# A change to a kernel

A Trainium2 kernel in Tile. Each change is traced through the code before it is run; then its result is given, and at the end why.

## The inputs

From the reference program:

~~~python
D_MODEL = 1024
BATCH = 1
SEQ = 256
DEPTH = 2
ROPE_THETA = 500000.0
ROPE_FRACTION = 4
NORM_EPS = 1e-6
Q_BLOCK = 128
H_A = 4
DH_A = 64
H_B = 4
DK_B = 128
DV_B = 128
CONV_B = 4
CHUNK_B = 64
H_C = 8
Q_LORA_C = 256
KV_LORA_C = 128
NOPE_C = 64
ROPE_C = 32
V_C = 64
H_D = 8
DH_D = 64
DIL_GROUPS = ((128, 1), (512, 4), (2048, 16))
N_DIL = 3
D_BLOCK = 128
N_BRANCH = 4
BRANCH_W = 512
DEEPNORM_ALPHA = (2.0 * DEPTH) ** 0.25
DEEPNORM_BETA = (8.0 * DEPTH) ** -0.25
IN_SPLITS = (
    H_A * 2 * DH_A, H_A * 2 * DH_A, H_A * 2 * DH_A,
    H_B * DK_B, H_B * DK_B, H_B * DV_B, H_B, H_B,
    Q_LORA_C, KV_LORA_C, ROPE_C,
    3 * N_DIL * H_D * DH_D,
    N_BRANCH * BRANCH_W,
    N_BRANCH * D_MODEL,
)
D_IN = sum(IN_SPLITS)
kernel_name = 'hybrid_gated_diff_delta_mla_dilated'
~~~

The reference program's inputs, by name, type and shape:

~~~text
x: float32 [1, 256, 1024]
c: float32 [1, 1024]
positions: int32 [1, 256]
w_ada: float32 [2, 1024, 3072]
b_ada: float32 [2, 3072]
w_in: float32 [2, 1024, 14248]
conv_b: float32 [2, 4, 1536]
a_log: float32 [2, 4]
dt_bias: float32 [2, 4]
out_norm_b: float32 [2, 128]
lambda_q1: float32 [2, 64]
lambda_k1: float32 [2, 64]
lambda_q2: float32 [2, 64]
lambda_k2: float32 [2, 64]
subln_g: float32 [2, 128]
q_norm_c: float32 [2, 256]
w_uq: float32 [2, 256, 768]
kv_norm_c: float32 [2, 128]
w_ukv: float32 [2, 128, 1024]
w_br: float32 [2, 4, 512, 1024]
w_out: float32 [2, 1024, 1024]
ln_g: float32 [2, 1024]
ln_b: float32 [2, 1024]
~~~

## The kernel

This version passes the check below. Parts that the changes do not touch are left out, as marked.

~~~python
import math
from contextlib import ExitStack
import numpy as np
import concourse.bass as bass
import concourse.tile as tile
from concourse import mybir
from concourse._compat import with_exitstack
F32 = mybir.dt.float32
F32R = mybir.dt.float32r
BF16 = mybir.dt.bfloat16
U8 = mybir.dt.uint8
I32 = mybir.dt.int32
# ... lines 13 to 16 left out
P = 128
DM = 1024
S = 256
DEPTH = 2
# ... lines 21 to 23 left out
THETA = 500000.0
LEVELS = (16, 32)
# ... lines 26 to 57 stand in the diff
    for name, n in (("c", 8), ("b_ada", 48), ("conv", 96), ("subln", 2), ("onorm", 2),
                    ("qn", 4), ("kvn", 2), ("lam", 8)):
# ... lines 60 to 63 left out
CF = {}
# ... lines 65 to 79 left out
        lo, hi = CF[name]
# ... lines 81 to 107 left out
def _layout(a):
    f32 = np.float32
    L = DEPTH
    out = {}
    out["x"] = np.ascontiguousarray(a["x"][0].reshape(2, P, DM).transpose(1, 0, 2))
    out["pos"] = np.ascontiguousarray(a["positions"][0].reshape(2, P).T)
    w = a["w_ada"].reshape(L, 4, 2, P, 3, DM)
    cols = [w[..., 0:2, q * UW:(q + 1) * UW].reshape(L, 4, 2, P, 512) for q in range(4)]
# ... lines 116 to 136 stand in the diff
    out["wukv"] = np.ascontiguousarray(w.transpose(0, 3, 1, 2, 4)).reshape(L, 2, P, 512)
    sm = np.zeros((P, NSM), f32)
    def put(name, v):
        lo, hi = SM[name]
        sm[:v.shape[0], lo:hi] = v.reshape(v.shape[0], hi - lo)
    put("c", a["c"][0].reshape(8, P).T)
# ... lines 143 to 160 left out
def kernel_body(ctx: ExitStack, tc: tile.TileContext, d, out, dbg=None, nlayers=DEPTH):
    nc = tc.nc
    V, A, T, G = nc.vector, nc.scalar, nc.tensor, nc.gpsimd
    def pool(name, bufs, **kw):
        return ctx.enter_context(tc.tile_pool(name=name, bufs=bufs, **kw))
    cpool = pool("cpool", 1)
# ... lines 167 to 172 left out
    s2 = pool("s2", 2)
# ... lines 174 to 176 left out
    def slab(which, shape, name):
        free = int(np.prod(shape[1:]))
        assert free <= 512, (name, shape)
        t = slabs[which].tile([P, 512], F32, tag="slab", name=name)[:shape[0], 0:free]
        if len(shape) == 3:
            t = t.rearrange("p (a b) -> p a b", b=shape[2])
        elif len(shape) == 4:
            t = t.rearrange("p (a b c) -> p a b c", b=shape[2], c=shape[3])
        return t
    def bank(which, shape, name):
        return banks[which].tile(shape, F32, tag=which, name=name)
    def fl(a):
        return a.rearrange("p a b -> p (a b)")
# ... lines 190 to 197 left out
    n0 = CF["tri"][0]
    nc.sync.dma_start(cf[:, 0:n0], d["cf"][:, 0:n0])
    def smc(name, i=0, n=1):
        lo = SM[name][0]
        return sm[:, lo + i:lo + i + n]
    def cfc(name, i=0):
        lo = CF[name][0] + i * P
        return cf[:, lo:lo + min(P, CF[name][1] - lo)]
    ident = cfc("ident")
    cb = cpool.tile([P, NCB], BF16, name="cb")
    cu = cpool.tile([P, 2, P], U8, name="cu")
# ... lines 209 to 211 left out
    maskb = cb[:, 1408:1536]
    negh = cpool.tile([P, 16], F32, name="negh")
# ... lines 214 to 221 stand in the diff
        a = V.tensor_scalar(bt, src, bias, None, ALU.add)
        b = G.tensor_tensor(dst, bt, negh[:, 0:n], ALU.pow)
        if mark:
            marks[f"eps{mark}"], marks[f"pow{mark}"] = a, b
    cth = cpool.tile([P, 8], F32, name="cth")
    A.activation(cth, smc("c", 0, 8), AF.Tanh, scale=0.5)
# ... lines 228 to 238 left out
    gateb = [None] * DEPTH
# ... lines 240 to 263 left out
        acc = slab("b", [P, 512], f"ada0{g}")
# ... lines 265 to 272 left out
        acc = slab("b", [P, 512], f"ada{l}{g}")
# ... lines 274 to 287 left out
    rt = {}
    def load_constants():
# ... lines 290 to 328 left out
        for lo, n in ((0, 8), (8, 16)):
            cc = cpool.tile([P, 2, 2, n], F32, name=f"cc{n}")
            ss = cpool.tile([P, 2, 2, n], F32, name=f"ss{n}")
# ... lines 332 to 335 left out
        lo = SM["lam"][0]
# ... lines 337 to 339 left out
        T.matmul(lps, ones, lamp, start=True, stop=True)
        lame = cpool.tile([P, 2, DEPTH], F32, name="lame")
        A.activation(lame, lps.rearrange("p (a b) -> p a b", a=2), AF.Exp)
        V.tensor_tensor(nlam, lame[:, 1, :], lame[:, 0, :], ALU.subtract)
        for l in range(DEPTH):
# ... lines 345 to 357 stand in the diff
        flat = []
        for i in insts:
            flat += i if isinstance(i, (list, tuple)) else [i]
# ... lines 361 to 374 stand in the diff
        mv = tiny.tile([P, 2], F32, tag="bnmv", name=f"bnmv{name}")
        V.bn_aggr(mv, fl(st))
        rs = tiny.tile([P, 1], F32, tag="bnrs", name=f"bnrs{name}")
        rstd(rs, mv[:, 1:2], EPS, 1, "ln", name)
        return mv[:, 0:1], rs
    def normalise(dst, src, t, st, name):
        mu, rs = ln_end(st, name)
        nmr = tiny.tile([P, 1], F32, tag="nmr", name=f"nmr{name}")
        marks[f"nmr{name}"] = V.scalar_tensor_tensor(nmr, mu, -1.0, rs, ALU.mult, ALU.mult)
        for u in range(4):
            A.activation(dst[u][:, t, :], src[u][:, t, :], AF.Identity, scale=rs, bias=nmr)
# ... lines 386 to 392 stand in the diff
        mx = tiny.tile([P, 1], F32, tag="mx", name=f"mx_{name}", bufs=6)
        V.tensor_tensor_reduce(out=dst, in0=sc, in1=mask, scale=-1.0, scalar=3.0e38, op0=ALU.add, op1=ALU.min,
                               accum_out=mx)
        A.activation(dst, dst, AF.Exp, scale=-1.0, bias=mx, accum_out=ssum)
    def pair_scores(lhs, rhs, t, tag, name, nb):
        n = P * (t + 1)
        if nb == 1:
            sc2 = bank("sc", [P, 2, n], f"sc_{name}")
            sc = [sc2[:, m, :] for m in range(2)]
        else:
            sc = [bank("sc", [P, n], f"sc{m}_{name}") for m in range(2)]
        for m in range(2):
            T.matmul(sc[m], lhs(m, t), rhs(m, n), start=True, stop=True)
        pr = slab(tag, [P, 2, n], f"pr_{name}")
        sm_ = tiny.tile([P, 2], F32, tag="smx", name=f"smx_{name}", bufs=6)
        for m in range(2):
            softmax(pr[:, m, :], sm_[:, m:m + 1], sc[m], caus[:, (1 - t) * P:2 * P], f"{name}{m}")
        V.reciprocal(sm_, sm_)
        return pr, sm_
    def causal_transpose(prs, m, tag, name):
        pt = bank("pt", [P, 3, P], f"pt_{name}")
        for i, (t, b) in enumerate(((0, 0), (1, 0), (1, 1))):
            T.transpose(pt[:, i, :], prs[t][:, m, b * P:(b + 1) * P], ident)
        pT = slab(tag, [P, 3, P], f"pT_{name}")
        A.copy(pT, pt)
        return pT
    deferred = []
# ... lines 420 to 465 stand in the diff
            for k in range(nk):
                wh, wl = w[f](k * P, P) if len(w) == 2 else w[0](k * UW + f * P, P)
                T.matmul(ps[:, f, :], wh, hh(k), start=(k == 0), stop=False)
                T.matmul(ps[:, f, :], wh, hl(k), start=False, stop=False)
# ... lines 470 to 490 stand in the diff
    streams = []
    def step_streams():
        for st in list(streams):
            st["credit"] += st["rate"]
            while st["credit"] >= 1.0:
# ... lines 496 to 506 left out
    def start(key, gen):
        st = {"gen": gen, "rate": RATE[key], "credit": 0.0}
        streams.append(st)
        return st
    def finish(st):
        while st in streams:
            advance(st)
    def add(srcs, fn):
# ... lines 515 to 527 stand in the diff
            return L.hl[:, k, :]
        def h_part(ts, ks):
            todo_ = [(k, t) for k in ks for t in ts]
            nt = len(ts)
            acts = []
            for c0 in range(0, len(todo_), 4):
                part = todo_[c0:c0 + 4]
                pt = bank("sc", [P, 4, P], f"hT{l}{ts[0]}{part[0][0]}")
                for i, (k, t) in enumerate(part):
                    T.transpose(pt[:, i, :], L.xn[k // 2][:, t, (k % 2) * P:(k % 2 + 1) * P], ident)
                for i in sorted({k // 2 for k, _ in part}):
                    for j in [j for j in range(0, 4, nt) if part[j][0] // 2 == i]:
                        k = part[j][0]
                        dst = L.hf[i][:, k % 2, ts[0] * P:(ts[-1] + 1) * P]
                        src = pt[:, j:j + nt, :].rearrange("p a b -> p (a b)")
# ... lines 543 to 547 left out
                    sl = (slice(None), slice(2 * i, 2 * i + 2), slice(ts[0] * P, (ts[-1] + 1) * P))
                    marks[f"hl{l}{i}"] = split(L.hh[sl], L.hl[sl], L.hf[i][:, :, sl[2]])
                    acts.append(marks["hi"])
            if l > 0:
                in_order(*acts)
            marks[f"h{l}{ks[0] // 2}"] = acts
        def layer_start(w):
# ... lines 555 to 562 stand in the diff
                xs = load_x(d["x"], "x0")
                L.xn = [slab("b", [P, 2, UW], f"xn{l}{u}") for u in range(4)]
                for t in range(2):
                    st = ln_begin(f"a{l}{t}")
# ... lines 567 to 623 stand in the diff
            def fn(w):
                if u == 0:
                    L.qkv = [[slab("b", [P, 2, 4, 64], f"bT{i}{cc}_{l}") for cc in range(2)] for i in range(3)]
                ps = feat_proj(w, hh, hl, 8, f"b{u}_{l}")
                y = slab("b", [P, 2, S], f"cy{u}_{l}")
                for j in range(2):
                    tl = 2 * u + j
                    wc = lambda tap: smc("conv", (l * 12 + tl) * 4 + tap)
                    A.activation(y[:, j, :], ps[:, j, :], AF.Copy, scale=wc(3))
                    for tap in (2, 1, 0):
                        sh = 3 - tap
                        V.scalar_tensor_tensor(y[:, j, sh:S], ps[:, j, 0:S - sh], wc(tap), y[:, j, sh:S],
                                               ALU.mult, ALU.add)
                th = slab("b", [P, 2, S], f"cth{u}_{l}")
                A.activation(th, y, AF.Tanh, scale=0.5)
                for j in range(2):
                    tl = 2 * u + j
                    for cc in range(2):
                        v_ = lambda a: a[:, j, cc * P:(cc + 1) * P].rearrange("p (c i) -> p c i", i=64)
                        V.scalar_tensor_tensor(L.qkv[tl // 4][cc][:, :, tl % 4, :], v_(th), 1.0, v_(y),
                                               ALU.add, ALU.mult)
                if u == 5:
                    L.sb = start("b", branch_b())
# ... lines 647 to 891 left out
        def do_cq(ps):
            L.pcq = ps
            L.sc = start("c", branch_c())
        def branch_c():
            ps, ckv = L.pcq, L.ckv
# ... lines 897 to 903 stand in the diff
            wukv = [slab("q", [P, 512], f"wukv{b}_{l}") for b in range(2)]
# ... lines 905 to 907 left out
                nc.sync.dma_start(wukv[b], d["wukv"][l, b])
# ... lines 909 to 915 stand in the diff
            rope(kpe, ckv[:, :, 128:160].unsqueeze(2), 1, 16, f"kpe{l}")
            yield
            ptc = bank("pt", [P, 2, S], f"ptc{l}")
            for t in range(2):
                for k in range(2):
                    T.transpose(ptc[:, k, t * P:(t + 1) * P], cns[t][:, k * P:(k + 1) * P], ident)
# ... lines 922 to 968 left out
            for hp in range(4):
                prs = []
                for t in range(2):
                    pr, rs = pair_scores(lambda m, t: qT[hp][:, m, t * P:(t + 1) * P],
# ... lines 973 to 979 left out
                po = bank("pt", [P, S], f"cpo{hp}_{l}")
                hs = lambda m: slice((2 * hp + m) * 64, (2 * hp + m + 1) * 64)
                for m in range(2):
                    T.matmul(po[64 * m:64 * m + 64, :], vC[0][:, hs(m)], fl(pTs[m][:, 0:2, :]), start=True, stop=False)
# ... lines 984 to 1008 stand in the diff
                    V.scalar_tensor_tensor(pr[:, 0, :], pr[:, 0, :], rs[:, 0:1], pr[:, 1, :], ALU.mult, ALU.add)
                    prs.append(pr)
                yield
# ... lines 1012 to 1018 stand in the diff
                for t in range(2):
                    A.copy(oas[t][:, h, :], po[:, t, :])
            for t in range(2):
                oa = oas[t]
                sq = slab("d", [P, 4, P], f"sqa{t}_{l}")
                A.activation(sq, oa, AF.Square, scale=128.0 ** -0.5)
                ra = tiny.tile([P, 4], F32, tag="ra", name=f"ra{t}_{l}")
                V.tensor_reduce(ra, sq, AX.X, ALU.add)
                rstd(ra, ra, EPS, 4, "a")
                V.tensor_tensor(oa, oa, ra.unsqueeze(2).to_broadcast([P, 4, P]), ALU.mult)
            yield
            L.oT[0] = [slab("o", [P, 2, S], f"oT0{i}_{l}") for i in range(2)]
            for t in range(2):
                pt = bank("pt", [P, 4, P], f"aot{t}_{l}")
                for h in range(4):
                    T.transpose(pt[:, h, :], oas[t][:, h, :], ident)
                for i in range(2):
                    A.activation(L.oT[0][i][:, :, t * P:(t + 1) * P], pt[:, 2 * i:2 * i + 2, :], AF.Copy,
# ... lines 1037 to 1061 stand in the diff
                for t in range(2):
                    nm = f"{hv}{hp}{m}{t}_{l}"
                    tt = slice(t, S, 2)
                    sc = bank("sc", [P, 512], f"dsc{nm}")
                    T.matmul(sc[:, 0:256], qkv[0, 0][r, hp, tt], qkv[1, 0][r, hp, :], start=True, stop=True)
# ... lines 1067 to 1069 left out
                    pr = slab("d", [P, 512], f"prd{nm}")
# ... lines 1071 to 1076 left out
            for hp in range(2):
                PTs = []
                for m in range(2):
# ... lines 1080 to 1082 left out
                    for t in range(2):
                        pt = bank("pt", [P, 4, P], f"dpt{hv}{hp}{m}{t}_{l}")
# ... lines 1085 to 1087 left out
                        A.copy(PT[t], pt)
                    PTs.append(PT)
                yield
                po = bank("pt", [P, S], f"dpo{hv}{hp}_{l}")
                for t in range(2):
# ... lines 1093 to 1099 stand in the diff
            bh, bl = [None, None], [None, None]
            mgs = {}
            def do_z(u):
                def fn(w):
                    if u == 0:
                        for st in {0: [L.sa], 1: [L.sb], 2: [L.sc], 3: L.sd}[n]:
                            finish(st)
                    ps = feat_proj(w, hh, hl, 8, f"z{n}{u}_{l}")
                    th = slab("p", [P, 2, S], f"zth{n}{u}_{l}")
                    A.activation(th, ps, AF.Tanh, scale=0.5)
                    V.scalar_tensor_tensor(fl(th), fl(th), 1.0, fl(ps), ALU.add, ALU.mult)
                    V.tensor_tensor(th, th, L.oT[n][u], ALU.mult)
                    bh[u] = slab("p", [P, 2, S], f"bh{n}{u}_{l}").bitcast(F32R)
                    bl[u] = slab("p", [P, 2, S], f"bl{n}{u}_{l}").bitcast(F32R)
# ... lines 1114 to 1155 stand in the diff
                    yield from ada_steps(l_, g)
            L.sada = start("ada", steps())
# ... lines 1158 to 1167 left out
        def do_out(w):
            finish(L.sada)
# ... lines 1170 to 1182 stand in the diff
                L.xn = [slab("b", [P, 2, UW], f"xn{l + 1}{u}") for u in range(4)]
                L.xd = dpool.tile([P, 2, DM], F32, tag="xd", name=f"xd{l + 1}")
# ... lines 1185 to 1203 stand in the diff
                mu, rs = ln_end(st, f"p{l}{t}")
                if more:
                    st = ln_begin(f"a{l + 1}{t}")
                for u in range(4):
# ... lines 1208 to 1210 left out
                    if more:
                        V.bn_stats(st[:, u, :], v_)
                        nc.sync.dma_start(L.xd[:, t, u * UW:(u + 1) * UW], v_)
                    else:
                        nc.sync.dma_start(out[t * P:(t + 1) * P, u * UW:(u + 1) * UW], v_)
                if more:
                    normalise(L.xn, xr, t, st, f"a{l + 1}{t}")
# ... lines 1218 to 1224 stand in the diff
        lay = layer_items(l, lay)
    todo = [i for i, (srcs, _) in enumerate(items) if srcs is not None]
    order = list(todo)
# ... lines 1228 to 1235 left out
    for i, (srcs, fn) in enumerate(items):
        if srcs is not None and i not in ready:
            prefetch(i)
        later = [j for j in order if j > i][:AHEAD]
        while later and i + 1 not in starts and any(j in starts for j in later):
            later.pop()
        after = i == 0 or i + 1 in starts
        if later and not after:
            prefetch(later[-1])
# ... lines 1245 to 1254 stand in the diff
    import concourse.bacc as bacc
    from concourse.bass_utils import run_bass_kernel_spmd
    arrays = _layout({k: np.asarray(v) for k, v in inputs.items()})
    nc = bacc.Bacc("TRN2", target_bir_lowering=False, num_devices=1)
    d = {k: nc.dram_tensor(f"in_{k}", v.shape, mybir.dt.from_np(v.dtype), kind="ExternalInput").ap()
# ... lines 1260 to 1265 left out
~~~

## The check

Each version is built for the chip and then run in the instruction-level simulator with its race detector on. The run must end, and the outputs must be finite and agree with the reference within bounds. A version can fail by a data race, a semaphore race, a deadlock, NaN or inf, wrong values, a read of memory that it has not written, or a refusal by the build. The simulator fills memory that was never written with NaN and refuses most reads of bytes that still belong to an earlier tile. Tile gives a tile its slot at its first write; tiles of one tag take their slots in the order in which the code first writes them, while other ready work may be reordered; a deadlock over slots is found when the kernel is built.

## Change 1, to the kernel above

~~~diff
--- before.py
+++ after.py
@@ -26,32 +26,42 @@
 OFF = dict(qa=0, ka=512, va=1024, qb=1536, kb=2048, vb=2560, beta=3072, decay=3076,
            cq=3080, ckv=3336, kpe=3464, qkvd=3496, z=8104, merge=10152)
 UW = 256
+TW = 512
 SLABS = {"b": 20, "q": 14, "c": 4, "d": 6, "tk": 2, "hf": 4, "p": 8, "o": 6}
 BANKS = {"mm": 3, "b": 2, "sc": 2, "pt": 1}
 W_RAW, W_HI, W_LO = 4, 4, 4
 AHEAD = 2
-HT1 = 3
 FIRST_POOL = (0, 1, 2, 3)
 NEARLY = 4
 EARLY_POOL = (0, 1, 2, 3)
 RATE = {"b": 1.0, "c": 2.0, "a": 1.0, "d": 1.0, "ada": 0.7}
-START_VECTOR = ((0, 0), (1, 0), (1, 1), (3, 1))
 def _unit_columns():
     units, where = [], {}
-    def add(name, start, n, feat):
-        where[name] = len(units)
-        for u in range(0, n, UW):
-            units.append((start + u, min(UW, n - u), feat))
-    add("ckv", OFF["ckv"], 160, False)
-    add("b", OFF["qb"], 1536, True)
-    add("cq", OFF["cq"], 256, False)
-    add("a", OFF["qa"], 1536, False)
-    add("d", OFF["qkvd"], 4608, False)
+    def add(name, ranges, feat=False):
+        where.setdefault(name, []).append(len(units))
+        units.append((ranges, feat))
+    d_ = lambda s, g, hv: (OFF["qkvd"] + ((s * 3 + g) * 2 + hv) * UW, UW)
+    add("first", [(OFF["cq"], 416), (OFF["beta"], 8)])
+    for i in range(3):
+        add("a", [(OFF["qa"] + TW * i, TW)])
+    for i in range(6):
+        add("b", [(OFF["qb"] + UW * i, UW)], True)
+    add("dv", [d_(2, 0, 0), d_(2, 0, 1)])
+    for hv in range(2):
+        for pair in DPAIRS:
+            add(f"d{hv}", [d_(s, g, hv) for s, g in pair])
     for n in range(4):
-        add(f"z{n}", OFF["z"] + 512 * n, 512, True)
-        add(f"m{n}", OFF["merge"] + 1024 * n, 1024, True)
-    return units, where
-UNITS, WHERE = _unit_columns()
+        for i in range(2):
+            add(f"z{n}", [(OFF["z"] + 512 * n + UW * i, UW)], True)
+        for i in range(2):
+            add(f"m{n}", [(OFF["merge"] + 1024 * n + TW * i, TW)])
+    pieces, o = [], 0
+    for ranges, feat in units:
+        pieces.append(range(o, o + (2 if feat else 4)))
+        o += len(pieces[-1])
+    return units, where, pieces
+DPAIRS = (((0, 0), (0, 1)), ((0, 2), (1, 0)), ((1, 1), (1, 2)), ((2, 1), (2, 2)))
+UNITS, WHERE, PIECES = _unit_columns()
 SM = {}
 def _small_layout():
     o = 0
@@ -116,21 +126,20 @@
     cols += [w[..., 2, b * 512:(b + 1) * 512] for b in range(2)]
     out["wada"] = np.ascontiguousarray(np.stack(cols, 1).transpose(0, 1, 2, 4, 3, 5))
     w_in = a["w_in"].reshape(L, 8, P, -1)
-    wi = np.zeros((L, len(UNITS), 2, P, 1024), f32)
-    for u, (c0, n, feat) in enumerate(UNITS):
-        cols = np.zeros((L, 8, P, UW), f32)
-        cols[..., :n] = w_in[..., c0:c0 + n]
-        if u == WHERE["ckv"]:
-            cols[..., n:n + 8] = w_in[..., OFF["beta"]:OFF["beta"] + 8]
+    wi = np.zeros((L, PIECES[-1][-1] + 1, P, 1024), f32)
+    for (ranges, feat), pc in zip(UNITS, PIECES):
+        cols = np.concatenate([w_in[..., c0:c0 + n] for c0, n in ranges], -1)
+        n = cols.shape[-1]
         if feat:
-            wi[:, u] = cols.reshape(L, 8, P, 2, P).transpose(0, 3, 2, 1, 4).reshape(L, 2, P, 1024)
+            wi[:, pc[0]:pc[-1] + 1] = cols.reshape(L, 8, P, 2, P).transpose(0, 3, 2, 1, 4).reshape(L, 2, P, 1024)
         else:
-            wi[:, u] = cols.reshape(L, 2, 4, P, UW).transpose(0, 1, 3, 2, 4).reshape(L, 2, P, 1024)
+            wi[:, pc[0]:pc[-1] + 1, :, 0:2 * n] = (cols.reshape(L, 4, 2, P, n).transpose(0, 1, 3, 2, 4)
+                                                   .reshape(L, 4, P, 2 * n))
     out["win"] = wi
-    w = a["w_br"].reshape(L, 4, 4, P, 4, UW)
-    out["wbr"] = np.ascontiguousarray(w.transpose(0, 1, 4, 3, 2, 5)).reshape(L, 4, 4, P, 1024)
-    w = a["w_out"].reshape(L, 2, 4, P, 4, UW)
-    out["wout"] = np.ascontiguousarray(w.transpose(0, 4, 1, 3, 2, 5)).reshape(L, 4, 2, P, 1024)
+    w = a["w_br"].reshape(L, 4, 2, 2, P, 2, TW)
+    out["wbr"] = np.ascontiguousarray(w.transpose(0, 1, 5, 2, 4, 3, 6)).reshape(L, 4, 2, 2, P, 1024)
+    w = a["w_out"].reshape(L, 4, 2, P, 2, TW)
+    out["wout"] = np.ascontiguousarray(w.transpose(0, 4, 1, 3, 2, 5)).reshape(L, 2, 4, P, 1024)
     w = a["w_uq"].reshape(L, 2, P, 768)
     out["wuq"] = np.ascontiguousarray(w.reshape(L, 2, P, 4, 192).transpose(0, 3, 2, 1, 4))
     w = a["w_ukv"].reshape(L, P, 8, 2, 64)
@@ -214,8 +223,6 @@
     G.memset(negh, -0.5)
     ones = cpool.tile([P, P], F32, name="ones")
     G.memset(ones, 1.0)
-    zero = cpool.tile([P, P], BF16, name="zero")
-    G.memset(zero, 0.0)
     marks = {}
     def rstd(dst, src, bias, n, tag, mark=None):
         bt = tiny.tile([P, n], F32, tag=f"rsb{tag}", name=f"rsb{tag}")
@@ -345,13 +352,13 @@
             li = 0.8 - 0.6 * math.exp(-0.3 * l)
             V.tensor_scalar(nlam[:, l:l + 1], nlam[:, l:l + 1], -li, None, ALU.add)
             V.tensor_scalar(subs[:, l:l + 1], smc("subln", l), 1.0 - li, None, ALU.mult)
-    def rope(dst, src, nh, n, name):
-        cc, ss = rt[n]
-        tmp = s2.tile([P, 2, nh, 2 * n], F32, tag="ropet", name=f"ropet_{name}")
-        ccb = cc.rearrange("p t a n -> p t (a n)").unsqueeze(2).to_broadcast([P, 2, nh, 2 * n])
-        ssb = ss.rearrange("p t a n -> p t (a n)").unsqueeze(2).to_broadcast([P, 2, nh, 2 * n])
-        V.tensor_tensor(tmp[:, :, :, 0:n], src[:, :, :, n:2 * n], ssb[:, :, :, 0:n], ALU.mult)
-        V.tensor_tensor(tmp[:, :, :, n:2 * n], src[:, :, :, 0:n], ssb[:, :, :, n:2 * n], ALU.mult)
+    def rope(dst, src, nh, n, name, t=None):
+        cc, ss = (a.rearrange("p t a n -> p t (a n)") for a in rt[n])
+        shape = [P, 2, nh, 2 * n] if t is None else [P, nh, 2 * n]
+        tmp = s2.tile(shape, F32, tag="ropet", name=f"ropet_{name}")
+        ccb, ssb = ((a.unsqueeze(2) if t is None else a[:, t].unsqueeze(1)).to_broadcast(shape) for a in (cc, ss))
+        V.tensor_tensor(tmp[..., 0:n], src[..., n:2 * n], ssb[..., 0:n], ALU.mult)
+        V.tensor_tensor(tmp[..., n:2 * n], src[..., 0:n], ssb[..., n:2 * n], ALU.mult)
         V.tensor_tensor(dst, src, ccb, ALU.mult)
         V.tensor_tensor(dst, dst, tmp, ALU.add)
     def in_order(*insts):
@@ -361,14 +368,6 @@
         for a, b in zip(flat, flat[1:]):
             tc.add_manual_dep(getattr(b, "ins", b), getattr(a, "ins", a).name, mybir.DependencyInfo(mybir.DependencyClass.NoSync, mybir.DependencyReason.SCHED_ONLY),
                               reason="order of issue")
-    def start_order():
-        m = marks
-        in_order(m["his00"], m["mod00"], m["h00"], m["his10"], m["his20"], m["his30"])
-        in_order(m["acc0"][7], m["los00"], m["hl00"], m["los10"])
-        in_order(m["acc2"][4], m["hl01"], m["acc2"][5])
-        in_order(m["acc3"][7], m["hl03"])
-        in_order(m["q0"][35], m["sum01"], m["q0"][36])
-        in_order(m["q1"][23], m["sum02"], m["q1"][24])
     def ln_begin(name):
         return tiny.tile([P, 4, 6], F32, tag="bnst", name=f"bnst{name}", bufs=3)
     def ln_end(st, name):
@@ -386,7 +385,7 @@
     def split(hi, lo, src, eng=V):
         marks["hi"] = A.copy(hi, src)
         if eng is G:
-            parts = (tuple(v[:, j:j + 512] for v in (lo, src, hi)) for j in range(0, src.shape[-1], 512))
+            parts = (tuple(v[:, j:min(j + 512, v.shape[-1])] for v in (lo, src, hi)) for j in range(0, src.shape[-1], 512))
             return [G.tensor_tensor(a, b, c.bitcast(F32), ALU.subtract) for a, b, c in parts]
         return [V.tensor_tensor(lo, src, hi.bitcast(F32), ALU.subtract)]
     def softmax(dst, ssum, sc, mask, name):
@@ -420,46 +419,62 @@
     def flush():
         while deferred:
             deferred.pop(0)()
+    def flush_but_last():
+        while len(deferred) > 1:
+            deferred.pop(0)()
     def natural(a, k, t):
         return a[:, k, t * P:(t + 1) * P]
     def parity(a, k, t):
         return a[:, k, :].rearrange("p (m t) -> p t m", t=2)[:, t, :]
     def load_w(src, name, place=None, eng=V):
+        n = src.shape[-1]
         w = wraw.tile([P, 1024], F32, tag="wr", name=f"wr{name}")
-        nc.sync.dma_start(w, src)
+        nc.sync.dma_start(w[:, 0:n], src)
         if place is None:
             width = 1024
             hi = [whp.tile([P, 1024], F32R, tag="wh", name=f"wh{name}")]
             lo = [wlp.tile([P, 1024], F32R, tag="wl", name=f"wl{name}")]
         else:
-            width = 512
+            width = n // 2
             hi = [slab(place(), [P, 512], f"wh{name}_{j}").bitcast(F32R) for j in range(2)]
             lo = [slab(place(), [P, 512], f"wl{name}_{j}").bitcast(F32R) for j in range(2)]
         marks[f"lo{name}"], marks[f"hi{name}"] = [], []
         for j, (a, b) in enumerate(zip(hi, lo)):
-            marks[f"lo{name}"] += split(a, b, w[:, j * width:(j + 1) * width], eng)
+            m = min(n, width)
+            marks[f"lo{name}"] += split(a[:, 0:m], b[:, 0:m], w[:, j * width:j * width + m], eng)
             marks[f"hi{name}"].append(marks["hi"])
-        def get(c0, n):
-            return tuple(a[c0 // width][:, c0 % width:c0 % width + n] for a in (hi, lo))
+        def get(c0, m):
+            return tuple(a[c0 // width][:, c0 % width:c0 % width + m] for a in (hi, lo))
         return get
     def spare():
         keys = ["q"] * 14 + ["d"] * 2
         return lambda: keys.pop(0)
-    def token_mm(ps, w, ah, al_, t, ks, first, last):
+    def token_mm(ps, w, ah, al_, t, p, first=False, last=False):
+        n = ps.shape[-1]
         ins = []
-        for k in ks:
-            wh, wl = w[k // 4]((k % 4) * UW, UW)
+        for i in range(2):
+            k = 2 * p + i
+            wh, wl = w[p](i * n, n)
             a, b = ah(k, t), al_(k, t)
-            ins.append(T.matmul(ps, a, wh, start=(k == first), stop=False))
-            ins.append(T.matmul(ps, b, wh, start=False, stop=False))
-            ins.append(T.matmul(ps, a, wl, start=False, stop=(k == last)))
+            ins.append(T.matmul(ps, a, wh, start=(first and i == 0), stop=False))
+            ins.append(T.matmul(ps, a, wl, start=False, stop=False))
+            ins.append(T.matmul(ps, b, wh, start=False, stop=(last and i == 1)))
         return ins
-    def token_proj(w, hh, hl, name, sel=natural):
-        ps = bank("mm", [P, 2, UW], name)
-        for t in range(2):
-            token_mm(ps[:, t, :], w, lambda k, t: sel(hh, k, t), lambda k, t: sel(hl, k, t), t, range(8), 0, 7)
-        flush()
-        return ps
+    SKEW = {4: ((0, 0), (1, 0), (0, 1), (2, 0), (1, 1), (3, 0), (2, 1), (3, 1)),
+            2: ((0, 0), (1, 0), (0, 1), (1, 1))}
+    def token_unit(w, ah, al_, name, done):
+        np_ = len(w)
+        ps = [None, None]
+        for p, t in SKEW[np_]:
+            if p == 0:
+                ps[t] = bank("mm", [P, TW], f"{name}{t}")
+            token_mm(ps[t], w, ah, al_, t, p, p == 0, p == np_ - 1)
+            if (p, t) == (1, 0):
+                flush()
+            if p == np_ - 1:
+                done(t, ps[t])
+                if t == 1:
+                    flush_but_last()
     def feat_proj(w, hh, hl, nk, name):
         ps = bank("mm", [P, 2, S], name)
         for f in range(2):
@@ -470,21 +485,22 @@
                 T.matmul(ps[:, f, :], wl, hh(k), start=False, stop=(k == nk - 1))
         flush()
         return ps
-    def rotated_transpose(dst, ps, scale, name):
-        tk = slab("tk", [P, 2, UW], f"tk{name}")
-        tv = tk.rearrange("p t (h n) -> p t h n", n=64)
-        pv = ps.rearrange("p t (h n) -> p t h n", n=64)
-        A.copy(tv[:, :, :, 16:64], pv[:, :, :, 16:64])
-        rope(tv[:, :, :, 0:16], pv[:, :, :, 0:16], 4, 8, name)
+    def rotated_transpose(dsts, scales, ps, t, name):
+        tk = slab("tk", [P, 8, 64], f"tk{name}")
+        pv = ps.rearrange("p (h n) -> p h n", n=64)
+        A.copy(tk[:, :, 16:64], pv[:, :, 16:64])
+        rope(tk[:, :, 0:16], pv[:, :, 0:16], 8, 8, name, t)
+        tf = fl(tk)
         def rest():
-            pt = bank("mm", [P, 2, S], f"tu_{name}")
-            for pr in range(2):
-                for t in range(2):
-                    T.transpose(pt[:, pr, t * P:(t + 1) * P], tk[:, t, pr * P:(pr + 1) * P], ident)
-            if scale == 1.0:
-                A.copy(dst, pt)
-            else:
-                A.mul(dst, pt, scale)
+            pt = bank("mm", [P, 4, P], f"tu_{name}")
+            for pr in range(4):
+                T.transpose(pt[:, pr, :], tf[:, pr * P:(pr + 1) * P], ident)
+            for j, (dst, scale) in enumerate(zip(dsts, scales)):
+                o, i = dst[:, :, t * P:(t + 1) * P], pt[:, 2 * j:2 * j + 2, :]
+                if scale == 1.0:
+                    A.copy(o, i)
+                else:
+                    A.mul(o, i, scale)
         deferred.append(rest)
     items = []
     starts = []
@@ -515,13 +531,17 @@
         items.append((srcs, fn))
     class Layer:
         pass
-    def first_halves(l):
-        return [d["win"][l, WHERE[n] + i, h] for n, i in (("ckv", 0), ("cq", 0), ("a", 0), ("a", 1)) for h in range(2)]
+    def pieces(l, name, i=0):
+        u = WHERE[name][i]
+        n = 1024 if UNITS[u][1] else 2 * sum(n for _, n in UNITS[u][0])
+        return [d["win"][l, q, :, 0:n] for q in PIECES[u]]
+    def first_pieces(l):
+        return pieces(l, "first") + pieces(l, "a", 0)
     def layer_items(l, prev):
         L = Layer()
         L.oT = {}
         def units(name, i=0):
-            return [d["win"][l, WHERE[name] + i, h] for h in range(2)]
+            return pieces(l, name, i)
         def hh(k):
             return L.hh[:, k, :]
         def hl(k):
@@ -555,8 +575,10 @@
             L.hh = hpool.tile([P, 8, S], F32R, tag="hh", name=f"hh{l}")
             L.hl = hpool.tile([P, 8, S], F32R, tag="hl", name=f"hl{l}")
             L.hf = [slab("hf", [P, 2, S], f"hf{l}{i}") for i in range(4)]
-            names = [("ckv", 0), ("cq", 0), ("a", 0), ("a", 1)]
-            ps = [bank("mm" if i < 3 else "b", [P, 2, UW], f"first{i}_{l}") for i in range(4)]
+            n0 = 424
+            ps = [[None, None], [None, None]]
+            def first_bank(i, t):
+                ps[i][t] = bank("b" if (i, t) == (1, 1) else "mm", [P, (n0, TW)[i]], f"first{i}{t}_{l}")
             ah, al_ = lambda k, t: natural(L.hh, k, t), lambda k, t: natural(L.hl, k, t)
             if prev is None:
                 L.xsrc = d["x"]
@@ -567,57 +589,62 @@
                     for u in range(4):
                         V.bn_stats(st[:, u, :], xs[u][:, t, :])
                     normalise(L.xn, xs, t, st, f"a{l}{t}")
-                for p_ in (a.rearrange("p t (b n) -> p (t b) n", n=P) for a in ps):
-                    T.matmul(p_, zero, zero.unsqueeze(1).to_broadcast([P, 4, P]), start=True, stop=False)
+                for i in range(2):
+                    for t in range(2):
+                        first_bank(i, t)
                 place = spare()
-                w = [[None, None] for _ in range(4)]
-                def load_half(i, h):
-                    nm, j = names[i]
-                    w[i][h] = load_w(units(nm, j)[h], f"s{i}{h}", None if i < 2 else place, V if (i, h) in START_VECTOR else G)
+                w = [[None] * 4 for _ in range(2)]
+                def load_piece(i, q):
+                    w[i][q] = load_w(first_pieces(l)[4 * i + q], f"s{i}{q}", place if q % 2 else None,
+                                     G if i == 0 else V)
                 def quarter(q):
                     ins = []
-                    for i in range(4):
+                    for i in range(2):
                         for t in range(2):
-                            ins += token_mm(ps[i][:, t, :], w[i], ah, al_, t, [2 * q, 2 * q + 1], -1, 7 if t == 1 else -1)
+                            ins += token_mm(ps[i][t], w[i], ah, al_, t, q, q == 0, q == 3)
                     marks[f"q{q}"] = ins
                 first_ada(0)
-                for i in range(4):
-                    load_half(i, 0)
+                for i in range(2):
+                    load_piece(i, 0)
                 h_part([0, 1], [0, 1])
                 first_ada(1)
+                for i in range(2):
+                    load_piece(i, 1)
                 h_part([0, 1], [2, 3])
                 quarter(0)
                 first_ada(2)
-                load_half(0, 1)
-                load_half(1, 1)
+                for i in range(2):
+                    load_piece(i, 2)
                 h_part([0, 1], [4, 5])
                 quarter(1)
                 first_ada(3)
-                load_half(2, 1)
-                load_half(3, 1)
+                for i in range(2):
+                    load_piece(i, 3)
                 h_part([0, 1], [6, 7])
                 quarter(2)
                 quarter(3)
-                start_order()
             else:
                 L.xsrc, L.xn = prev.xd, prev.xn
                 w = prev.early + w
-                w = [w[2 * i:2 * i + 2] for i in range(4)]
+                w = [w[0:4], w[4:8]]
                 h_part([0], range(8))
                 for t in range(2):
-                    for i in range(4):
-                        if t == 0 and i == HT1:
-                            h_part([1], range(8))
-                        token_mm(ps[i][:, t, :], w[i], ah, al_, t, range(8), 0, 7)
+                    for i in range(2):
+                        first_bank(i, t)
+                        for p in range(4):
+                            if (t, i, p) == (0, 1, 2):
+                                h_part([1], range(8))
+                            token_mm(ps[i][t], w[i], ah, al_, t, p, p == 0, p == 3)
             do_ckv(ps[0])
-            do_cq(ps[1])
-            take_a(0, ps[2])
-            take_a(1, ps[3])
+            do_cq(ps[0])
+            for t in range(2):
+                take_a(0)(t, ps[1][t])
         starts.append(len(items))
-        add(None if prev is None else first_halves(l)[NEARLY:NEARLY + 4], layer_start)
+        add(None if prev is None else first_pieces(l)[NEARLY:NEARLY + 4], layer_start)
         def do_ckv(ps):
             L.ckv = sp.tile([P, 2, 168], F32, tag="ckv", name=f"ckv{l}")
-            A.copy(L.ckv, ps[:, :, 0:168])
+            for t in range(2):
+                A.copy(L.ckv[:, t, :], ps[t][:, 256:424])
             if l == 0:
                 load_constants()
         def do_b(u):
@@ -897,7 +924,7 @@
             cst = tiny.tile([P, 2, 2], F32, tag="cst", name=f"cst{l}")
             for t in range(2):
                 sq = slab("c", [P, 256], f"sqc{t}_{l}")
-                A.activation(sq, ps[:, t, :], AF.Square, scale=1.0 / 16, accum_out=cst[:, 0, t:t + 1])
+                A.activation(sq, ps[t][:, 0:256], AF.Square, scale=1.0 / 16, accum_out=cst[:, 0, t:t + 1])
                 A.activation(sq[:, 0:P], ckv[:, t, 0:P], AF.Square, scale=128.0 ** -0.5, accum_out=cst[:, 1, t:t + 1])
             rstd(fl(cst), fl(cst), EPS, 4, "c")
             wuq = [slab("q", [P, 2, 192], f"wuq{hp}_{l}") for hp in range(4)]
@@ -909,7 +936,7 @@
             cns = []
             for t in range(2):
                 cn = slab("c", [P, 384], f"cn{t}_{l}")
-                V.tensor_scalar(cn[:, 0:256], ps[:, t, :], cst[:, 0, t:t + 1], None, ALU.mult)
+                V.tensor_scalar(cn[:, 0:256], ps[t][:, 0:256], cst[:, 0, t:t + 1], None, ALU.mult)
                 V.tensor_scalar(cn[:, 256:384], ckv[:, t, 0:P], cst[:, 1, t:t + 1], None, ALU.mult)
                 cns.append(cn)
             kpe = s2.tile([P, 2, 1, 32], F32, tag="kpe", name=f"kpe{l}")
@@ -984,25 +1011,28 @@
                 for m in range(2):
                     T.matmul(po[64 * m:64 * m + 64, P:2 * P], vC[1][:, hs(m)], pTs[m][:, 2, :], start=False, stop=True)
                 A.copy(L.oT[2][hp // 2][:, hp % 2, :], po)
-        L.qa, L.ka, L.va = [], [], []
-        def take_a(u, ps):
-            dst = slab("q", [P, 2, S], f"qkva{u}_{l}")
-            (L.qa, L.ka, L.va)[u // 2].append(dst)
-            if u < 4:
-                rotated_transpose(dst, ps, 0.125 if u < 2 else 1.0, f"a{u}_{l}")
-            else:
-                A.copy(dst, ps)
-            if u == 5:
-                L.sa = start("a", branch_a())
-        for u in range(2, 6):
-            add(units("a", u), lambda w, u=u: take_a(u, token_proj(w, L.hh, L.hl, f"a{u}_{l}")))
+        L.qkva = [None] * 3
+        def take_a(u):
+            dst = L.qkva[u] = [slab("q", [P, 2, S] if u < 2 else [P, TW], f"qkva{u}{j}_{l}") for j in range(2)]
+            def done(t, ps):
+                if u < 2:
+                    rotated_transpose(dst, (0.125 if u == 0 else 1.0,) * 2, ps, t, f"a{u}{t}_{l}")
+                else:
+                    A.copy(dst[t], ps)
+                    if t == 1:
+                        L.sa = start("a", branch_a())
+            return done
+        def token_item(name, sel, done):
+            return lambda w: token_unit(w, lambda k, t: sel(L.hh, k, t), lambda k, t: sel(L.hl, k, t), name, done())
+        for u in range(1, 3):
+            add(units("a", u), token_item(f"a{u}_{l}", natural, lambda u=u: take_a(u)))
         def branch_a():
             oas = [slab("q", [P, 4, P], f"oas{t}_{l}") for t in range(2)]
             for h in range(4):
                 prs = []
                 for t in range(2):
-                    pr, rs = pair_scores(lambda m, t: L.qa[h // 2][64 * m:64 * m + 64, h % 2, t * P:(t + 1) * P],
-                                         lambda m, n: L.ka[h // 2][64 * m:64 * m + 64, h % 2, 0:n], t, "d",
+                    pr, rs = pair_scores(lambda m, t: L.qkva[0][h // 2][64 * m:64 * m + 64, h % 2, t * P:(t + 1) * P],
+                                         lambda m, n: L.qkva[1][h // 2][64 * m:64 * m + 64, h % 2, 0:n], t, "d",
                                          f"a{h}{t}_{l}", 2)
                     V.tensor_tensor(rs[:, 1:2], rs[:, 1:2], nlam[:, l:l + 1], ALU.mult)
                     V.tensor_scalar(pr[:, 1, :], pr[:, 1, :], rs[:, 1:2], None, ALU.mult)
@@ -1012,7 +1042,7 @@
                 pT = causal_transpose(prs, 0, "d", f"a{h}_{l}")
                 yield
                 po = bank("pt", [P, 2, P], f"apo{h}_{l}")
-                vh = lambda b: L.va[h // 2][:, b, (h % 2) * P:(h % 2 + 1) * P]
+                vh = lambda b: L.qkva[2][b][:, h * P:(h + 1) * P]
                 T.matmul(po[:, 0, :], pT[:, 0, :], vh(0), start=True, stop=True)
                 T.matmul(po[:, 1, :], pT[:, 1, :], vh(0), start=True, stop=False)
                 T.matmul(po[:, 1, :], pT[:, 2, :], vh(1), start=False, stop=True)
@@ -1037,25 +1067,34 @@
                                  scale=subs[:, l:l + 1])
         L.oT[3] = [None, None]
         L.sd = [None, None]
-        def do_d(hv, s, g, qkv):
-            def fn(w):
-                u = (s * 3 + g) * 2 + hv
-                ps = token_proj(w, L.hh, L.hl, f"d{u}_{l}", sel=parity if s == 2 and g > 0 else natural)
-                dst = qkv[s, g] = slab("q", [P, 2, S], f"dq{u}_{l}")
-                if s == 2:
-                    A.copy(dst, ps)
-                else:
-                    rotated_transpose(dst, ps, 0.125 if s == 0 else 1.0, f"d{u}_{l}")
-                if s == 2 and g == 2:
-                    L.sd[hv] = start("d", branch_d(hv, qkv))
-            return fn
+        def take_v(key, qkv, then):
+            dst = [slab("q", [P, TW], f"dv{key}{t}_{l}") for t in range(2)]
+            qkv[key] = dst
+            def done(t, ps):
+                A.copy(dst[t], ps)
+                if t == 1:
+                    then()
+            return done
+        def take_qk(pair, hv, qkv):
+            dst = [slab("q", [P, 2, S], f"dq{hv}{s}{g}_{l}") for s, g in pair]
+            qkv.update(zip(pair, dst))
+            return lambda t, ps: rotated_transpose(dst, [0.125 if s == 0 else 1.0 for s, _ in pair], ps, t,
+                                                   f"d{hv}{pair[0][0]}{pair[0][1]}{t}_{l}")
         def d_units(hv):
             qkv = {}
-            for s in range(3):
-                for g in range(3):
-                    add(units("d", (s * 3 + g) * 2 + hv), do_d(hv, s, g, qkv))
+            for i, pair in enumerate(DPAIRS[0:3]):
+                add(units(f"d{hv}", i), token_item(f"d{hv}{i}_{l}", natural, lambda pair=pair: take_qk(pair, hv, qkv)))
+            if hv == 0:
+                add(units("dv"), token_item(f"dv_{l}", natural, lambda: take_v("v0", L.v0, lambda: None)))
+            def go():
+                L.sd[hv] = start("d", branch_d(hv, qkv))
+            add(units(f"d{hv}", 3), token_item(f"d{hv}3_{l}", parity, lambda: take_v("v12", qkv, go)))
+        L.v0 = {}
         def branch_d(hv, qkv):
             L.oT[3][hv] = slab("o", [P, 2, S], f"oT3{hv}_{l}")
+            def val(g, kt, f_):
+                c = hv * UW if g == 0 else (g - 1) * UW
+                return (L.v0["v0"] if g == 0 else qkv["v12"])[kt][:, c + f_:c + f_ + 64]
             def scores(hp, m):
                 r = slice(64 * m, 64 * m + 64)
                 prs = []
@@ -1093,7 +1132,7 @@
                     for i, (g, b, kt) in enumerate(((0, 0, 0), (0, 1, 1), (1, 2, t), (2, 3, t))):
                         for m in range(2):
                             f_ = (2 * hp + m) * 64
-                            T.matmul(po[64 * m:64 * m + 64, t * P:(t + 1) * P], qkv[2, g][:, kt, f_:f_ + 64],
+                            T.matmul(po[64 * m:64 * m + 64, t * P:(t + 1) * P], val(g, kt, f_),
                                      PTs[m][t][:, b, :], start=(i == 0), stop=(i == 3))
                 A.copy(L.oT[3][hv][:, hp, :].rearrange("p (m t) -> p m t", t=2), po.rearrange("p (t m) -> p m t", t=2))
         def phase(n, first, last):
@@ -1114,42 +1153,49 @@
                     split(fl(bh[u]), fl(bl[u]), fl(th))
                 return fn
             def do_m(u):
-                def fn(w):
-                    ps = feat_proj(w, hh, hl, 8, f"m{n}{u}_{l}")
-                    mgs[u] = slab("p", [P, 2, S], f"mg{n}{u}_{l}")
-                    A.activation(mgs[u], ps, AF.Tanh, scale=0.5)
-                return fn
+                def done(t, ps):
+                    mgs[u, t] = slab("p", [P, TW], f"mg{n}{u}{t}_{l}")
+                    A.activation(mgs[u, t], ps, AF.Tanh, scale=0.5)
+                return token_item(f"m{n}{u}_{l}", natural, lambda: done)
             def do_br(u):
-                def fn(w):
-                    ps = feat_proj(w, lambda k: bh[k // 2][:, k % 2, :], lambda k: bl[k // 2][:, k % 2, :], 4,
-                                   f"br{n}{u}_{l}")
-                    mg = mgs[u]
+                def done(t, ps):
+                    mg = mgs[u, t]
                     if first:
-                        if u == 0:
-                            L.acc = [slab("hf", [P, 2, S], f"acc{l}{i}") for i in range(4)]
-                        V.scalar_tensor_tensor(fl(L.acc[u]), fl(mg), 1.0, fl(ps), ALU.add, ALU.mult)
+                        if (u, t) == (0, 0):
+                            L.acc = {}
+                        L.acc[u, t] = slab("hf", [P, TW], f"acc{l}{u}{t}")
+                        V.scalar_tensor_tensor(L.acc[u, t], mg, 1.0, ps, ALU.add, ALU.mult)
                     else:
-                        V.scalar_tensor_tensor(fl(mg), fl(mg), 1.0, fl(ps), ALU.add, ALU.mult)
-                        V.tensor_tensor(L.acc[u], L.acc[u], mg, ALU.add)
+                        V.scalar_tensor_tensor(mg, mg, 1.0, ps, ALU.add, ALU.mult)
+                        V.tensor_tensor(L.acc[u, t], L.acc[u, t], mg, ALU.add)
                     if last:
-                        if u == 0:
+                        if (u, t) == (0, 0):
                             keys = ["o"] * 6 + ["c"] * 2
                             part = lambda nm: [slab(keys.pop(0), [P, 2, S], f"{nm}{l}{i}").bitcast(F32R) for i in range(4)]
                             L.mh, L.ml = part("mh"), part("ml")
-                        A.mul(L.mh[u], L.acc[u], 0.25)
-                        V.scalar_tensor_tensor(fl(L.ml[u]), fl(L.acc[u]), 0.25, fl(L.mh[u].bitcast(F32)),
-                                               ALU.mult, ALU.subtract)
-                return fn
+                        deferred.append(lambda: merged_T(u, t))
+                tok = lambda a: lambda k, t: a[k // 2][:, k % 2, t * P:(t + 1) * P]
+                return lambda w: token_unit(w, tok(bh), tok(bl), f"br{n}{u}_{l}", done)
+            def merged_T(u, t):
+                pt = bank("mm", [P, 4, P], f"mT{u}{t}_{l}")
+                for j in range(4):
+                    T.transpose(pt[:, j, :], L.acc[u, t][:, j * P:(j + 1) * P], ident)
+                for j in range(2):
+                    i, ts = 2 * u + j, slice(t * P, (t + 1) * P)
+                    src = pt[:, 2 * j:2 * j + 2, :]
+                    A.mul(L.mh[i][:, :, ts], src, 0.25)
+                    V.scalar_tensor_tensor(L.ml[i][:, :, ts], src, 0.25, L.mh[i][:, :, ts].bitcast(F32),
+                                           ALU.mult, ALU.subtract)
             for u in range(2):
                 add(units(f"z{n}", u), do_z(u))
-            for u in range(4):
+            for u in range(2):
                 add(units(f"m{n}", u), do_m(u))
                 if last and u == 0:
                     add(None, load_out)
-                add([d["wbr"][l, n, u]], do_br(u))
+                add([d["wbr"][l, n, u, p] for p in range(2)], do_br(u))
         def load_out(_):
             place = spare()
-            L.wo = [load_w(d["wout"][l, u, h], f"o{u}{h}_{l}", place) for u in (2, 3) for h in range(2)]
+            L.wo = [load_w(d["wout"][l, 1, p], f"o{p}_{l}", place) for p in range(4)]
         def start_ada(_):
             def steps():
                 for l_, g in [(l, 4), (l, 5)] + [(l + 1, g) for g in range(4) if l + 1 < nlayers]:
@@ -1170,13 +1216,13 @@
             if l + 1 < nlayers:
                 keys = ["p"] * 8 + ["b"] * 4 + ["c"] * 2 + ["tk"] * 2
                 L.early = [load_w(s_, f"early{i}_{l}", lambda: keys.pop(0), G if i in EARLY_POOL else V)
-                           for i, s_ in enumerate(first_halves(l + 1)[0:NEARLY])]
+                           for i, s_ in enumerate(first_pieces(l + 1)[0:NEARLY])]
             lnw = [[slab("b", [P, 512], f"{nm}{b}_{l}") for b in range(2)] for nm in ("lng", "lnb")]
             for i, nm in enumerate(("lng", "lnb")):
                 for b in range(2):
                     nc.sync.dma_start(lnw[i][b], d[nm][l:l + 1, b * 512:(b + 1) * 512].to_broadcast([P, 512]))
             lw = lambda i, u: lnw[i][u // 2][:, (u % 2) * UW:(u % 2 + 1) * UW]
-            wo = [w[0:2], w[2:4], L.wo[0:2], L.wo[2:4]]
+            wo = [w, L.wo]
             xr = L.xr
             more = l + 1 < nlayers
             if more:
@@ -1185,19 +1231,21 @@
             tok = lambda a: lambda k, t: a[k // 2][:, k % 2, t * P:(t + 1) * P]
             ah, al_ = tok(L.mh), tok(L.ml)
             for t in range(2):
-                ps = [None] * 4
-                order = [(u, range(8)) for u in range(4)]
-                if t == 0:
-                    order = [(u, range(6)) for u in range(3)] + [(u, (6, 7)) for u in range(3)] + [(3, range(8))]
+                ps = [None] * 2
+                order = [(0, (0, 1)), (1, (0, 1)), (0, (2, 3)), (1, (2, 3))] if t == 0 else [(0, range(4)), (1, range(4))]
                 st = ln_begin(f"p{l}{t}")
-                for u, ks in order:
+                for u2, ks in order:
                     if ks[0] == 0:
-                        ps[u] = bank("mm" if u < 3 else "b", [P, UW], f"y{u}{t}_{l}")
-                    token_mm(ps[u], wo[u], ah, al_, t, ks, 0, 7)
-                    if ks[-1] == 7:
+                        ps[u2] = bank("mm" if (u2, t) != (1, 1) else "b", [P, TW], f"y{u2}{t}_{l}")
+                    for p in ks:
+                        token_mm(ps[u2], wo[u2], ah, al_, t, p, p == 0, p == 3)
+                    if t == 0 and (u2, ks[0]) == (1, 0):
+                        flush()
+                    for u in (2 * u2, 2 * u2 + 1) if ks[-1] == 3 else ():
                         gy = slab("d", [P, UW], f"gy{u}{t}_{l}")
                         v_ = xr[u][:, t, :]
-                        g0 = V.tensor_tensor(gy, ps[u], gateb[l][u // 2][:, (u % 2) * UW:(u % 2 + 1) * UW], ALU.mult)
+                        sl = slice((u % 2) * UW, (u % 2 + 1) * UW)
+                        g0 = V.tensor_tensor(gy, ps[u2][:, sl], gateb[l][u2][:, sl], ALU.mult)
                         V.scalar_tensor_tensor(v_, v_, ALPHA, gy, ALU.mult, ALU.add)
                         g1 = V.bn_stats(st[:, u, :], v_)
                         marks[f"gy{u}{t}"] = g0, g1
@@ -1218,7 +1266,7 @@
             if more:
                 nm = f"a{l + 1}0"
                 in_order(marks["eps" + nm], *marks["gy01"], marks["nmr" + nm], *marks["gy11"], *marks["gy21"], marks["gy31"][0])
-        add([d["wout"][l, u, h] for u in range(2) for h in range(2)], do_out)
+        add([d["wout"][l, 0, p] for p in range(4)], do_out)
         return L
     lay = None
     for l in range(nlayers):
@@ -1245,10 +1293,6 @@
         fn(ready.pop(i, None))
         if later and after:
             prefetch(later[-1])
-            if i + 1 in starts and i > 0:
-                nm = f"a{starts.index(i + 1)}0"
-                pieces = [marks[f"lo{i + 1}_{j}"] for j in range(4)]
-                in_order(pieces[0], pieces[1], marks[f"pow{nm}"], pieces[2], pieces[3])
         if srcs is not None:
             step_streams()
 def kernel(**inputs):
~~~

### Trace

1. The hunks, in order.
   - Constants and `_unit_columns`: units may be 512 wide, become 2 or 4 pieces, and gain a joined "first" unit of 416+8 = 424 columns.
   - `_layout`: `win`, `wbr` and `wout` are repacked per piece.
   - `zero` and `start_order` are removed.
   - `rope` gains `t`.
   - `split` and `load_w` take narrow pieces.
   - `token_mm`, `token_unit` with `SKEW`, and `flush_but_last` are rewritten ("mm" banks).
   - `rotated_transpose` works per token half ("tk" slab, "mm" bank).
   - `layer_start` uses four [P,424]/[P,512] banks (three "mm", one "b").
   - `do_ckv` and `branch_c` read `ps[t]`.
   - `take_a` and `branch_a` use `L.qkva` ("q" slabs).
   - The d units become pairs plus `take_v`.
   - `do_m`, `do_br` and `merged_T` become token-major ("p", "hf", "o", "c").
   - `do_out` uses 512-wide banks.
   - The tail `in_order` is removed.

2. Weight pieces. For "first", n = 2·424 = 848. Without `place`, the width is 1024 and `m = min(848, 1024)` = 848. `get(424, 424)` then gives columns 424:848 of one tile, all written. With `place`, the width is 424, so `get(424, 424)` picks tile 1, columns 0:424, also written. On GpSimd the chunks are 0:512 and 512:848, because of `min(j + 512, v.shape[-1])`. The array packs `2 * n` columns as (k of the pair, n), which agrees with `w[p](i * n, n)`. No unwritten column is read here.

3. Accumulation without `zero`. Could one start flag clear another group's bits? Each group now has its own bank: `ps[i][t] = bank(...)` with at most 512 fp32 columns, 2 KiB. `start=(first and i == 0)` falls on the first of its 24 matmuls. The PSUM page of the Trainium skill says that such a matmul clears its whole bank × quadrants, and here nothing else is open in that bank. The memset `zero` has no remaining printed reader.

4. "mm" slots after layer 0's start. first00 and first01 stay held for `branch_c`, and first10 is freed once `rotated_transpose` has read it. Item b0 comes next and asks for a "mm" bank, b0_0. At the end of `feat_proj`, `flush()` asks for a "mm" bank for `tu_` twice. Is that a deadlock? The b0_0 bank drains in `do_b`, which needs no "tk" slab.

   The other two slots are freed by `A.activation(sq, ps[t][:, 0:256], ...)` and `V.tensor_scalar(cn[:, 0:256], ps[t][:, 0:256], ...)`. These stand later in the code, emitted by `step_streams()` after a1 or an earlier item. They need only "c" slabs (sqc0, sqc1, cn0, cn1, four of four) and tiny tiles, none of which waits for "tk" or "mm". They are ready work that may be placed ahead, so no cycle shows in the printed lines, though the margin is thin. The tag of the `lps` bank is left out.

5. `take_a` for unit 0. The definition begins with `dst = L.qkva[u] = [slab("q", ...) for j in range(2)]`, and only the returned `done` writes. Item units call it once per unit: `lambda u=u: take_a(u)`, then `done()` once in `token_item`, so both t share one `dst`.

   In `layer_start` the call is `for t in range(2): take_a(0)(t, ps[1][t])`. Traced:
   - t=0: `take_a(0)` makes slabs X0, X1; `L.qkva[0]` = [X0, X1]; the deferred `rest` keeps X and t=0.
   - t=1: `take_a(0)` runs again and makes slabs Y0, Y1; `L.qkva[0]` = [Y0, Y1]; the deferred `rest` keeps Y and t=1.

   When flushed, the first `rest` writes `dst[:, :, 0:128]` of X, and the second writes `dst[:, :, 128:256]` of Y.

6. Does anything else write Y's columns 0:128 or read X? The printed writers of `L.qkva` entries are only `done` through `rotated_transpose` and `A.copy(dst[t], ps)`. The other `take_a` calls have u = 1, 2 and touch other entries. Nothing restores `L.qkva[0]` to X. So Y0 and Y1 keep 128 of each 256-column row unwritten.

   The reader is `branch_a`, with `L.qkva[0][h // 2][64 * m:64 * m + 64, h % 2, t * P:(t + 1) * P]`. For h=0, t=0, m=0 this is Y0, partitions 0:64, block 0, columns 0:128, all unwritten. It is the stationary operand of the first score matmul of branch a in layer 0. The "q" slots served the spare start weights in layer 0 (`keys = ["q"] * 14 + ...`), so those bytes belong to an earlier tile, or were never written. Either way the read is refused.

7. Remaining places. `take_qk` and `take_v` allocate once per unit through `done()`, and both t land in the same `dst`. `val` reads `L.v0["v0"]` at column `hv * UW + f_`, at most 256+192+64 = 512, inside the slab.

8. `merged_T`: is the lambda's u, t late-bound? They are parameters of `do_br` and `done`, so each call keeps its own. Merges (0,0), (0,1) and (1,0) run before `do_out`, the last through `flush_but_last`. Merge (1,1) runs at the flush after (1,(0,1)) in `do_out`, before pieces 2 and 3 read `mh[2]`, `mh[3]`. Until then only `mh[0]`, `mh[1]` are read at t=0.

9. `do_out` banks: two "mm" for t=0, a third for `mT`; at t=1 one "mm" and one "b". This fits. Early slabs: 4 loads × 4 = 16 keys, matching 8+4+2+2.

10. Weighing. The deadlock suspicion of step 4 has a way out in the printed lines. Step 5 is certain on any schedule: half of branch a's query slabs is never written because `take_a(0)` is called inside the t loop. The forecast is that the build succeeds and the simulator stops at branch a's first score matmul, on a read of bytes its tile never wrote.

Verdict before the run: it reads memory that it has not written, or goes out of bounds (chance of passing: 4 in 100).

### Result

The version read memory that it had not written, or went out of bounds.

~~~text
RuntimeError: Attempt to read data for sbuf tensor qkva00_0_612 (id: 132) accessed memory that's potentially conflicting with
  - wls01_1_295 (line 189, id: 73)
~~~

## Trying a fix

Step 5 found this fault. The message names qkva00_0, the slab X0 or Y0 of unit 0 in layer 0, and wls01_1, the low part of first-item piece (0, 1), which earlier held those "q" bytes. A repair has to call take_a(0) once, outside the loop over t, so both halves share one pair.

~~~diff
--- before.py
+++ after.py
@@ -638,6 +638,7 @@
             do_ckv(ps[0])
             do_cq(ps[0])
+            done_a = take_a(0)
             for t in range(2):
-                take_a(0)(t, ps[1][t])
+                done_a(t, ps[1][t])
         starts.append(len(items))
         add(None if prev is None else first_pieces(l)[NEARLY:NEARLY + 4], layer_start)
~~~

With one call, the two deferred transposes write columns 0:128 and 128:256 of the same two slabs, which branch_a then reads fully. The "q" tag also holds two slabs fewer. The main risk is a second fault that the refused read hid: a wrong value further on in the rewritten merge or output part, or an ordering fault from the removed constraints. The slot deadlock is unlikely, since the failing version was built and began to run. Chance of passing: 77 in 100.

The patched version passed the check.

The run confirms the cause, and the check found no later fault; the patched version was not run on a chip. The patch cures the fault: both halves now reach the pair that `branch_a` reads. It gives up no overlap and no part of the change. "X0 or Y0" leaves open what step 6 settles: it is Y0, since nothing reads X. The printed lines show no other call of this kind to mend.

## Why change 1 failed

The rule, from the code, is that both token halves must fill the one pair of tiles that is read. Before the change, `take_a(u, ps)` took one bank with both halves and was called once per unit, so one `dst` received everything.

A chip would be harmed too (not run): by the code, leftover bytes would enter branch a's scores as queries for the first 128 tokens.

The trace in hindsight. The forecast was right. Steps 5 and 6 decided it, the one with the two slab pairs, the other with the unwritten half and its reader. The message settles step 6's open alternative, "belong to an earlier tile, or were never written": the bytes belonged to an earlier tile, a start weight slab. It does not name the instruction, so the first score matmul remains the likely reader.

Step 6's second case, memory never written, could also be ruled out from the code, since `keys = ["q"] * 14 + ["d"] * 2` puts start weights in all 14 "q" slots.

Step 4's order, "emitted by `step_streams()` after a1", rested on left-out item lines. The patched version passed with that code unchanged, which settles the doubt about a slot deadlock.

To carry over. When a change turns a function into one that allocates tiles and returns a callback for each half, check at every call site that the allocating call happens once for all halves. A loop that calls it per half leaves the kept tile partly unwritten.
